# A change to a kernel

A Trainium2 kernel in raw Bass. Each change is traced through the code before it is run; then its result is given, and at the end why.

## The inputs

From the reference program:

~~~python
D_MODEL = 1024
BATCH = 1
SEQ = 1024
DEPTH = 1
GRID_W = 64
CTX_LEN = 256
MIX_W = D_MODEL
GDN_W = MIX_W // 2
GDN_DK = 128
GDN_DV = 128
GDN_HEADS = GDN_W // GDN_DV
SSM_W = MIX_W - GDN_W
SSM_HEADDIM = 64
SSM_HEADS = SSM_W // SSM_HEADDIM
SSM_GROUPS = 2
SSM_STATE = 128
SHORT_CONV = 3
CHUNK = 64
D_FF = ((8 * D_MODEL // 3 + 127) // 128) * 128
FFN_CONV = 3
EPS = 1e-6
GDN_SPLITS = (GDN_HEADS * GDN_DK, GDN_HEADS * GDN_DK, GDN_HEADS * GDN_DV, GDN_W, 2 * GDN_HEADS, 2 * GDN_HEADS)
SSM_SPLITS = (SSM_W, SSM_W, SSM_GROUPS * SSM_STATE, SSM_GROUPS * SSM_STATE, 2 * SSM_HEADS)
IN_DIM = sum(GDN_SPLITS) + sum(SSM_SPLITS)
GDN_CONV_CH = 2 * GDN_HEADS * GDN_DK + GDN_HEADS * GDN_DV
SSM_CONV_CH = SSM_W + 2 * SSM_GROUPS * SSM_STATE
D_RNN = 1024
RNN_BLOCKS = 8
RNN_BLOCK_W = D_RNN // RNN_BLOCKS
CONV_W = 4
LRU_C = 8.0
N_HEADS = 8
QK_NOPE = 128
QK_ROPE = 64
QK_DIM = QK_NOPE + QK_ROPE
V_DIM = 128
Q_LORA = 256
KV_LORA = 256
ROPE_THETA = 10000.0
Q_BLOCK = 128
def setup_inputs(seed=0):
    out = dict(first_inputs(seed))
    for name, value in second_inputs(seed + 1).items():
        if name != "x":
            out[name + "_2"] = value
    return out
def setup_inputs(seed=0):
    import zlib
    import numpy as np
    out = dict(_drawn_inputs(seed))
    spreads = {}
    factors = {'ctx': 3.374,
     'c_ctx': 3.836,
     'gdn_norm_g': 2.763,
     'ssm_conv_b': 3.003,
     'ssm_norm_g': 2.704,
     'ffn_conv_b': 3.46,
     'lru_ba_2': 64.0,
     'lru_bx_2': 38.251,
     'q_norm_g_2': 4.246,
     'kv_norm_g_2': 2.754,
     'qk_norm_q_g_2': 4.05,
     'qk_norm_k_g_2': 4.253,
     'router_bg_2': 18.594,
     'router_be_2': 15.554,
     'conv_b_2': 4.267}
    for name, (base, spread) in spreads.items():
        noise = np.random.default_rng([zlib.crc32(name.encode()), seed]).standard_normal(out[name].shape)
        drawn = base * np.exp(spread * noise) if base else spread * noise
        out[name] = jnp.asarray(drawn.astype(out[name].dtype))
    for name, factor in factors.items():
        out[name] = (out[name] * factor).astype(out[name].dtype)
    return out
~~~

## The kernel

This version passes the check below. Parts that the changes do not touch are left out, as marked.

~~~python
import numpy as np
from contextlib import ExitStack, contextmanager
import concourse.bass as bass
from concourse import mybir
from concourse.alu_op_type import AluOpType as ALU
F32 = mybir.dt.float32
I32 = mybir.dt.int32
U32 = mybir.dt.uint32
ACT = mybir.ActivationFunctionType
AX = mybir.AxisListType
P = 128
BANK = 512
D = 1024
KT = D // P
SEQ, CTX = 1024, 256
NX, NC = SEQ // P, CTX // P
NT = NX + NC
T = SEQ + CTX
EPS = 1e-6
GH, SH, SG = 4, 8, 2
# ... lines 21 to 23 left out
NQKV, NXBC = 12, 8
# ... lines 25 to 27 left out
GRID = 64
# ... lines 29 to 36 left out
_n = 0
# ... lines 38 to 47 left out
_n = 0
# ... lines 49 to 58 left out
class Chain:
    def __init__(self, eng, sem, base=0):
        self.eng, self.sem, self.base, self.n = eng, sem, base, 0
# ... lines 62 to 67 left out
def stage(nc, *names):
    number = next(STAGE_NUMBERS)
    sems = [nc.alloc_semaphore(f"{n}_s{number}") for n in names]
# ... lines 71 to 73 left out
def chunks_of(total, first=0):
    out = [(0, first)] if first else []
    at = first
# ... lines 77 to 80 left out
def load_constants(nc, S, io, tri):
    with stage(nc, "consts_in") as (consts_in,):
        with nc.Block() as block:
            @block.sync
            def _(sp):
# ... lines 86 to 89 left out
                sp.dma_start(S.row[:, :], io["rows"].partition_broadcast(P)).then_inc(consts_in, 16)
                sp.wait_ge(consts_in, 80)
def front(nc, S, io, x_stage, h, high, low, pj):
    GROUP, N_W, N_U, FIRST = BANK, 3, 3, 4
    with ExitStack() as ctx, stage(
# ... lines 95 to 111 left out
        with nc.Block() as block:
            @block.sync
            def _(sp):
                for t in range(NT):
                    src = io["ctx"][t * P:(t + 1) * P, :] if t < NC else io["x"][(t - NC) * P:(t - NC + 1) * P, :]
                    sp.dma_start(rows[:, t, :], src).then_inc(rows_in[t], 16)
# ... lines 118 to 122 left out
                sp.dma_start(pj.raw[:, :, :], io["w_proj"][0]).then_inc(first_in, 16)
                sp.wait_ge(raw_stored, 16)
            @block.tensor
            def _(pe):
# ... lines 127 to 145 left out
                for t in range(NC, NT):
                    pe.wait_ge(rows_in[t], 16)
                    if t - NC >= N_U:
                        pe.wait_ge(raw_taken, t - NC - N_U + 1)
                    turn(t - NC, t).then_inc(raw_turned, 1)
# ... lines 151 to 165 left out
            def _(act):
                c0, e0 = VEC["c"][0], VEC["eps"][0]
                act.wait_ge(cleared, 1)
                nc.scalar.activation(sc[:, :, 0], S.vec[:, c0:c0 + KT], ACT.Silu).then_inc(silu_done, 1)
                nc.scalar.activation(sc[:, :, 1], S.vec[:, c0 + KT:c0 + 2 * KT], ACT.Silu).then_inc(silu_done, 1)
                for t in range(NT):
                    act.wait_ge(rows_in[t], 16)
                    if t >= 2:
                        act.wait_ge(squared, t - 1)
                    nc.scalar.activation(square[:, t % 2, :], rows[:, t, :], ACT.Square, accum_out=ss[:, t:t + 1]).then_inc(squared, 1)
                act.wait_ge(squared, NT)
                nc.scalar.activation(ss[:, :], ss[:, :], ACT.Sqrt, bias=S.vec[:, e0:e0 + 1], scale=1.0 / D).then_inc(rooted, 1)
                act.wait_ge(inverted, 1)
                for t in range(NT):
                    if t >= NC:
                        act.wait_ge(raw_turned, t - NC + 1)
                    nc.scalar.activation(rows[:, t, :], rows[:, t, :], ACT.Copy, scale=ss[:, t:t + 1]).then_inc(scaled, 1)
                    if t == NC:
                        act.wait_ge(raw_taken, NX)
                        act.dma_start(S.xT_dram[:, :, :], x_stage[:, :, CTX:T]).then_inc(raw_stored, 16)
# ... lines 186 to 190 left out
            def _(pool):
# ... lines 192 to 196 left out
                nc.gpsimd.tensor_copy(rounded(pj.high[:, :, :]), pj.raw[:, :, :]).then_inc(w_high_done, 1)
                pool.wait_ge(w_high_done, 2)
                nc.gpsimd.tensor_tensor(rounded(pj.low[:, :, :]), pj.raw[:, :, :], pj.high[:, :, :], ALU.subtract)
# ... lines 200 to 204 left out
            def _(dve):
# ... lines 206 to 208 left out
                for t in range(NC, NT):
                    dve.wait_ge(raw_turned, t - NC + 1)
                    nc.vector.tensor_copy(x_stage[:, :, cols(t)], ps_u[(t - NC) % N_U][:, :, :]).then_inc(raw_taken, 1)
# ... lines 212 to 230 left out
                for t in range(NT):
                    dve.wait_ge(turned, t + 1)
                    which = 1 if t < NC else 0
# ... lines 234 to 240 left out
N_TOK = 14
SLOTS = NT + NC
STEPS = NT
def over(ap, shape):
    return ap.unsqueeze(2).to_broadcast(shape)
# ... lines 246 to 265 stand in the diff
        tile = lambda n, w: ctx.enter_context(nc.sbuf_tensor(f"pj_{n}", [P, KT, w], F32))
        self.ws, self.ws_high, self.ws_low = [tile(f"ws_{n}", 32) for n in ("raw", "high", "low")]
        self.raw, self.high, self.low = [tile(f"first_{n}", P) for n in ("raw", "high", "low")]
def projections(nc, S, io, tri, high, low, pj):
    tiles = projection_tiles()
    MODS, M0 = 4 * KT, 2 * KT
    N, RING = len(tiles), 4
    W2 = T + 3
    pads = [1, 2, 2]
    units = [m for m, t in enumerate(tiles) if t.unit]
    turned = [m for m, t in enumerate(tiles) if t.turns]
    stored = [m for m, t in enumerate(tiles) if t.feat is not None]
    convs = [m for m, t in enumerate(tiles) if t.conv is not None]
    with ExitStack() as ctx, stage(
            nc, "w_in0", "w_in1", "high_taken", "w_split", "chunk_done0", "chunk_done1", "chunk_done2", "free0", "free1",
            "free2", "convolved", "activated", "squared", "summed", "norms_taken", "rooted",
            "turn_done", "turn_free", *[f"feat_out{b}" for b in range(RING)], "tok_out0", "tok_out1", "small_turned", "small_taken", "gates_in",
# ... lines 283 to 286 left out
        (convolved, activated, squared, summed, norms_taken, rooted, turn_done, turn_free) = sems[10:18]
        feat_out, tok_out = sems[18:22], sems[22:24]
# ... lines 289 to 291 left out
        bank = lambda n: ctx.enter_context(nc.psum_tensor(f"pj_{n}", [P, BANK], F32))
        raw_w = [pj.raw, tile("w_raw1", [P, KT, P])]
# ... lines 294 to 297 left out
        raw, con = tile("raw", [P, 2, W2]), tile("con", [P, 2, W2])
        act_t = [tile(f"act{b}", [P, T]) for b in range(RING)]
        sq = tile("sq", [P, T])
        tok = [tile(f"tok{b}", [P, NT, P]) for b in range(2)]
        key_norm, key_inverse = tile("key_norm", [P, GH, NT]), tile("key_inverse", [P, GH, NT])
        sm_rows, sm = tile("small_rows", [32, T]), tile("small_tok", [P, NT, 32])
# ... lines 304 to 314 left out
        turns_before = lambda m: sum(len(tiles[n].turns) for n in range(m))
        uses_before = lambda m, c: 1 + sum(1 for n in range(m) for cc, _, _ in tiles[n].chunks if cc == c)
        count = lambda some, m: sum(1 for n in some if n < m)
        slot_uses = lambda m: sum(1 for n in turned if n < m and count(turned, n) % 2 == count(turned, m) % 2)
        slot_stores = lambda m, b: sum(1 for n in stored if n < m and n % RING == b)
        with nc.Block() as block:
            @block.sync
            def _(sp):
# ... lines 323 to 327 left out
                def load(m):
                    if m >= 3:
                        sp.wait_ge(w_split, m - 2)
                    sp.dma_start(raw_w[m % 2][:, :, :], io["w_proj"][m]).then_inc(w_in[m % 2], 16)
                def store(m):
# ... lines 333 to 340 stand in the diff
                        if t.z is not None:
                            sp.dma_start(S.z_dram[:, t.z, :], tok[b][:, NC:NT, :]).then_inc(tok_out[b], 32)
                        else:
                            sp.dma_start(S.tok_dram[:, t.tok, 0:T], tok[b][:, :, :]).then_inc(tok_out[b], 16)
                            sp.dma_start(S.tok_dram[:, t.tok, T:T + CTX], tok[b][:, 0:NC, :]).then_inc(tok_out[b], 16)
                for m in range(1, N):
# ... lines 347 to 353 left out
                    if m == N - 1:
                        sp.wait_ge(record_done, 1)
                        sp.dma_start(S.small_dram[:, 0:NT, :, :], small[:, :, :, :]).then_inc(gates_out, 16)
                        sp.dma_start(S.small_dram[:, NT:SLOTS, :, :], small[:, 0:NC, :, :]).then_inc(gates_out, 16)
                        sp.wait_ge(rows_taken, n_spans)
                        sp.dma_start(S.rows_dram[:, 0:T], rows[:, :]).then_inc(gates_out, 16)
                        sp.dma_start(S.rows_dram[:, T:T + CTX], rows[:, 0:CTX]).then_inc(gates_out, 16)
# ... lines 361 to 364 left out
                for b in range(RING):
                    sp.wait_ge(feat_out[b], 32 * slot_stores(N, b))
# ... lines 367 to 370 left out
            def _(pool):
                for m in range(1, N):
                    (w_high, w_low), w = parts[m % 2], raw_w[m % 2]
                    pool.wait_ge(w_in[m % 2], 16 * ((m + 1) // 2))
                    if m >= 2:
                        pool.wait_ge(chunk_done[2], m)
                        pool.wait_ge(convolved, count(convs, m - 1))
# ... lines 378 to 381 left out
            def _(pe):
# ... lines 383 to 388 left out
                def turn(m, which):
                    t = tiles[m]
                    for u in which:
                        if u >= len(t.turns):
# ... lines 393 to 400 left out
                        for i, a in enumerate(range(*t.turns[u])):
                            last = nc.tensor.transpose(ps_t[n % 2][:, i * P:(i + 1) * P], act_t[m % RING][:, a * P:(a + 1) * P], S.ident)
                        last.then_inc(turn_done, 1)
                def sums(m, part):
                    if m < 0 or not tiles[m].unit:
# ... lines 406 to 412 stand in the diff
                        last.then_inc(summed, 1)
                def decay_work(step):
                    if step == 0:
                        pe.wait_ge(gates_done, 1)
                        for d in range(2):
# ... lines 418 to 421 left out
                    elif 1 <= step <= n_spans:
                        a0, a1 = spans[step - 1]
                        pe.wait_ge(cols_taken, 1)
                        if step >= 3:
                            pe.wait_ge(rows_taken, step - 2)
                        for a in range(a0, a1):
                            last = nc.tensor.transpose(ps_b[step % 2][0:24, (a - a0) * P:(a - a0 + 1) * P],
                                                       g_cum[:, a, :, :].rearrange("p d h -> p (d h)"), S.ident)
                        last.then_inc(rows_turned, 1)
                for c, at, n in tiles[0].chunks:
                    product(ps[c][0:32, 0:n], ws_high, ws_low, at, n).then_inc(chunk_done[c], 1)
                for m, t in enumerate(tiles):
                    if m >= 1:
                        pe.wait_ge(w_split, m)
                    for i, (c, at, n) in enumerate(t.chunks):
                        pe.wait_ge(free[c], uses_before(m, c))
                        last = product(ps[c][:, 0:n], *parts[m % 2], at, n)
                        last.then_inc(chunk_done[c], 1)
                        if i == 0 and m == 0:
                            pe.wait_ge(free[1], 1)
                            pe.wait_ge(free[2], 1)
# ... lines 443 to 449 stand in the diff
                                turn(m - 2, (0, 1))
                        if c == 2:
                            sums(m - 1, 0)
                            if m >= 2:
# ... lines 454 to 458 left out
            def _(act):
                def taken(m, c):
                    act.wait_ge(chunk_done[c], uses_before(m, c) + 1)
                def keep_turned(m, which):
                    t = tiles[m]
                    b = count(turned, m) % 2
                    for u in which:
                        if u >= len(t.turns):
                            continue
                        n, (a0, a1) = turns_before(m) + u, t.turns[u]
# ... lines 469 to 471 left out
                        if t.conv is not None and 2 * GH <= t.conv < NQKV:
                            act.wait_ge(rooted, 1)
                            for i, a in enumerate(range(a0, a1)):
                                last = nc.scalar.activation(tok[b][:, a, :], ps_t[n % 2][:, i * P:(i + 1) * P], ACT.Copy,
                                                            scale=key_norm[:, t.conv - 2 * GH, a:a + 1])
                        else:
                            last = nc.scalar.activation(tok[b][:, a0:a1, :].rearrange("p a c -> p (a c)"), ps_t[n % 2][:, 0:(a1 - a0) * P],
# ... lines 479 to 483 left out
                def gate_activations():
# ... lines 485 to 487 left out
                    nc.scalar.activation(neg_a[:, :, 0:GH], S.row[:, r0:r0 + 8].rearrange("p (d h) -> p d h", d=2), ACT.Exp)
                    nc.scalar.activation(neg_a[:, :, GH:12], S.row[:, r1:r1 + 16].rearrange("p (d h) -> p d h", d=2),
                                         ACT.Exp).then_inc(act_done, 1)
                    for d in range(2):
                        last = nc.scalar.activation(small[:, :, d, C_BETA:C_BETA + GH], sm[:, :, 8 + 4 * d:12 + 4 * d], ACT.Sigmoid)
                    last.then_inc(act_done, 1)
                act.wait_ge(zeroed, 1)
                act.wait_ge(c_in, 16)
                nc.scalar.activation(c_row[:, :], c_row[:, :], ACT.Silu).then_inc(c_ready, 1)
                for c, at, n in tiles[0].chunks:
                    act.wait_ge(chunk_done[c], 1)
                    nc.scalar.activation(sm_rows[:, at:at + n], ps[c][0:32, 0:n], ACT.Copy).then_inc(free[c], 1)
                for m, t in enumerate(tiles):
                    out = act_t[m % RING]
                    if m >= RING:
                        if tiles[m - RING].feat is not None:
                            act.wait_ge(feat_out[m % RING], 32 * slot_stores(m, m % RING))
                        if tiles[m - RING].turns:
                            act.wait_ge(turn_done, turns_before(m - RING + 1))
                    for c, at, n in t.chunks:
                        taken(m, c)
                        if t.z is not None:
                            last = nc.scalar.activation(out[:, at:at + n], ps[c][:, 0:n], ACT.Silu)
                        else:
                            if count(convs, m - 1):
# ... lines 513 to 519 stand in the diff
                            if m >= 2:
                                keep_turned(m - 2, (0, 1))
                        if c == 2 and m >= 2:
                            keep_turned(m - 2, (2,))
                    if m == 1:
# ... lines 525 to 534 left out
                        act.wait_ge(rows_turned, step)
                        nc.scalar.activation(rows[:, a0 * P:a1 * P], ps_b[step % 2][0:24, 0:(a1 - a0) * P], ACT.Copy).then_inc(rows_taken, 1)
                    if t.z is not None:
                        act.wait_ge(free[2], uses_before(m + 1, 2))
                        act.sem_inc(activated, 1)
# ... lines 540 to 553 stand in the diff
            def _(dve):
                link = Chain(dve, chain)
                tt, stt = nc.vector.tensor_tensor, nc.vector.scalar_tensor_tensor
                link(nc.vector.memset(raw[:, :, :], 0.0))
                dve.sem_inc(zeroed, 1)
                def gate_inputs():
                    r0, r1 = ROW["gdn_dt_bias"][0], ROW["ssm_dt_bias"][0]
                    dve.wait_ge(small_taken, 1)
                    for d in range(2):
                        tt(t_["u"][:, :, d, 0:GH], sm[:, :, 4 * d:4 * d + 4], under(S.row[:, r0 + 4 * d:r0 + 4 * d + 4], NT, GH), ALU.add)
                        link(tt(t_["u"][:, :, d, GH:12], sm[:, :, 16 + 8 * d:24 + 8 * d],
                                under(S.row[:, r1 + 8 * d:r1 + 8 * d + 8], NT, SH), ALU.add))
# ... lines 566 to 592 left out
                def norms():
                    dve.wait_ge(summed, U)
                    by_head = lambda first: ps_sum[:, first * NT:(first + GH) * NT].rearrange("p (h t) -> p h t", t=NT)
                    nc.vector.tensor_scalar(S.query_eps[:, :, :].rearrange("p t h -> p h t"), by_head(0)[:, :, NC:NT], EPS, EPS * P,
# ... lines 597 to 604 left out
                def modulate(i):
                    dve.wait_ge(mod_in[i % 2], 16 * (i // 2 + 1))
                    if i == 0:
                        dve.wait_ge(c_ready, 1)
                    link(tt(w_mod[i % 2][:, :], w_mod[i % 2][:, :], c_row[:, :], ALU.mult))
# ... lines 610 to 625 stand in the diff
                        gates()
                    if m == NORMS:
                        norms()
                    if m == DECAYS:
                        decay_columns()
# ... lines 631 to 652 left out
class DirectionSems:
    def __init__(self, sems):
        self.feat_in, self.rows_in, self.tok_in = sems[0:3], sems[3:5], sems[5:7]
        (self.masked, self.decay_done, self.pool_done, self.prods_done, self.raw_copied, self.bc_copied, self.mixed_done, self.ant_done,
         self.p_done, self.pm_done, self.xx_done, self.x_done, self.xt0_done, self.ks_done, self.r_done, self.y_done, self.y_copied,
         self.z_done, self.z_copied, self.v_done, self.vnew_done, self.new_done, self.state_done, self.qs_taken, self.out_ready,
         self.out_taken, self.yx_ready, self.yx_taken, self.off_ready, self.off_taken, self.hx_ready, self.step_done, self.kept_s,
         self.kept_h) = sems[7:]
class DirectionBuffers:
    def __init__(self, tile, d):
        self.feat = [tile(f"feat{j}{d}", N_FEAT * P) for j in range(3)]
        self.nums = [tile(f"nums{j}{d}", NSMALL) for j in range(3)]
        self.tok = [tile(f"tokp{j}{d}", N_TOK * P) for j in range(2)]
        self.DT = [tile(f"DT{d}{j}", 12 * P) for j in range(2)]
        self.QKT = [tile(f"QKT{d}{j}", GW) for j in range(2)]
        self.ANT = [tile(f"ANT{d}{j}", GW) for j in range(2)]
        self.BC, self.WT = tile(f"BC{d}", SG * P), tile(f"WT{d}", 2 * GW)
        self.XX, self.Pm = tile(f"XX{d}", 2 * GH * SP), tile(f"Pm{d}", GH * SP)
        self.X, self.XT = self.XX[:, 0:GH * SP], self.XX[:, GH * SP:2 * GH * SP]
        self.vnew, self.xde = tile(f"vnew{d}", GW), tile(f"xde{d}", GW)
        self.S, self.H = tile(f"S{d}", GW), tile(f"H{d}", GW)
        self.keptS, self.keptH = tile(f"keptS{d}", GW), tile(f"keptH{d}", GW)
        self.Z = tile(f"Z{d}", GW)
# ... lines 676 to 678 left out
def recurrences(nc, S, acc):
    names = DIRECTION_SEMS
    with ExitStack() as ctx, stage(nc, *[f"{n}_{d}" for d in range(2) for n in names], "chain", "zeroed",
# ... lines 682 to 688 left out
        bank = [[ctx.enter_context(nc.psum_tensor(f"bk{d}{n}", [P, BANK], F32)) for n in "abcd"] for d in range(2)]
# ... lines 690 to 692 left out
        gate_slot = lambda n: NC + GATED_EARLY[n]
# ... lines 694 to 700 left out
        heads = lambda ap: ap.rearrange("p (h c) -> p h c", c=P)
        h64 = lambda ap: ap.rearrange("p (h c) -> p h c", c=SP)
        feat = lambda s, d, n: buf[d].feat[s % 3][:, n * P:(n + 1) * P]
# ... lines 704 to 735 left out
        def load_features(eng, s, d):
            eng.dma_start(heads(buf[d].feat[s % 3][:, :])[:, feats(s), :],
                          S.feat_dram[:, feats(s), cols(s, d)]).then_inc(sem[d].feat_in[s % 3], 16)
# ... lines 739 to 742 left out
        with nc.Block() as block:
            @block.sync
            def _(sp):
                def gate_loads(n):
# ... lines 747 to 749 left out
                    sp.dma_start(heads(gate_z[b]), S.z_dram[:, :, t * P:(t + 1) * P]).then_inc(g_in[b], 16)
                    sp.dma_start(heads(gate_x[b]), S.tok_dram[:, 2 * GH:3 * GH, (NC + t) * P:(NC + t + 1) * P]).then_inc(g_in[b], 16)
# ... lines 752 to 956 left out
            def _(act):
# ... lines 958 to 965 left out
                def raw(s, d):
# ... lines 967 to 972 left out
                def group_raw(s, d):
# ... lines 974 to 978 left out
                    copy(buf[d].BC[:, :], bank[d][1][:, 0:SG * P]).then_inc(sem[d].bc_copied, 1)
# ... lines 980 to 988 left out
                def gate_roots(n):
                    act.wait_ge(y_gated, n + 1)
                    act.wait_ge(o_squared, n + 1)
                    nc.scalar.activation(gate_sq[n % 2], row_y(n), ACT.Square, accum_out=ss_of(n, 4, 1)).then_inc(y_squared, 1)
# ... lines 993 to 1028 left out
            def _(pool):
# ... lines 1030 to 1044 left out
                def mixed(s, d):
# ... lines 1046 to 1058 left out
                    mul(heads(QKT[:, :]), heads(QKT[:, :]), over(num(s, d, C_NBETA, 4), [P, 4, P])).then_inc(sem[d].mixed_done, 1)
                def right_sides(s, d):
# ... lines 1061 to 1063 left out
                    mul(heads(k_tok(s, d)), heads(k_tok(s, d)), over(num(s, d, C_EDB, 4), [P, 4, P])).then_inc(sem[d].pool_done, 1)
# ... lines 1065 to 1068 left out
                def kept_state(s, d):
# ... lines 1070 to 1072 left out
                    mul(heads(B.keptS[:, :]), heads(B.S[:, :]), over(ec(s, d, 12, 4), [P, 4, P])).then_inc(sem[d].kept_s, 1)
# ... lines 1074 to 1078 left out
                def gate_weighted(n):
                    pool.wait_ge(g_in[n % 2], 32 * (n // 2 + 1))
                    mul(h64(gate_x[n % 2]), h64(gate_x[n % 2]), over(S.row[:, d0:d0 + 8], [P, 8, SP])).then_inc(g_weighted, 1)
                def gate_scaled(n):
                    pool.wait_ge(g_inverted, n + 1)
                    pool.wait_ge(o_gated, n + 1)
                    mul(heads(row_o(n)), heads(row_o(n)), over(ss_of(n, 0, 4), [P, 4, P])).then_inc(g_scaled, 1)
# ... lines 1086 to 1305 left out
class Source:
    def __init__(self, high, x, low):
        self.high, self.x, self.low = high, x, low
    def part(self, first, n):
        return Source(self.high[:, 0:n, :], self.x[:, first:first + n, :], self.low[:, first:first + n, :])
def high_parts(nc, act, src, high_done):
    for k in range(src.x.shape[1]):
        nc.scalar.activation(rounded(src.high[:, k, :]), src.x[:, k, :], ACT.Copy).then_inc(high_done, 1)
def low_parts(nc, dve, src, high_done, low_done):
    for k in range(src.x.shape[1]):
        dve.wait_ge(high_done, k + 1)
        nc.vector.tensor_tensor(rounded(src.low[:, k, :]), src.x[:, k, :], src.high[:, k, :], ALU.subtract).then_inc(low_done, 1)
def mix_out(nc, S, io, acc, mix, h, w_first, ff_parts, xT, spare, stream, ps_ff):
    FIRST = SEQ // (2 * P)
    with ExitStack() as ctx, stage(nc, "in0", "in1", "w_in0", "w_in1", "w_high_done", "w_split", "x_weighted", "y_gated", "o_gated", "summed",
# ... lines 1321 to 1331 left out
        raw = [spare[:, 2 + b, :].rearrange("p (k c) -> p k c", c=P) for b in range(2)]
        ff_raw = [spare[:, b, :].rearrange("p (k c) -> p k c", c=P) for b in range(2)]
        middle = lambda c: slice(1, 3) if c == 0 else slice(0, 4, 3)
        part = lambda ap, c: ap.rearrange("p (a c) -> p a c", c=2 * P)[:, middle(c), :]
        pieces = lambda ap: ap.rearrange("p (a c) -> p a c", c=2 * P)
        TURNED = sorted(GATED_EARLY) + [t for t in range(NX) if t not in GATED_EARLY]
# ... lines 1338 to 1342 left out
        sq, y_rows = sqr, [y_row, acc_sq]
# ... lines 1344 to 1348 left out
        heads = lambda ap: ap.rearrange("p (h c) -> p h c", c=P)
# ... lines 1350 to 1353 left out
        with nc.Block() as block:
            @block.sync
            def _(sp):
                def gates(j):
# ... lines 1358 to 1361 left out
                    sp.dma_start(xs[b].rearrange("p (n c) -> p n c", c=P),
                                 S.tok_dram[:, 2 * GH:3 * GH, (NC + t) * P:(NC + t + 1) * P]).then_inc(loaded[b], 16)
                def weights(m):
                    if m >= 2:
                        sp.wait_ge(w_split, m - 1)
                    sp.dma_start(raw[m % 2][:, :, :], feature_tiles(io["w_out"])[:, :, m * P:(m + 1) * P]).then_inc(w_in[m % 2], 16)
# ... lines 1368 to 1403 left out
            def _(pool):
                mul = lambda out, a, b: nc.gpsimd.tensor_tensor(out, a, b, ALU.mult)
                def weighted(j):
                    pool.wait_ge(loaded[j % 2], 32 * (j // 2 + 1))
                    mul(h64(xs[j % 2]), h64(xs[j % 2]), over(S.row[:, d0:d0 + 8], [P, 8, SP])).then_inc(x_weighted, 1)
# ... lines 1409 to 1417 left out
                for c in range(2):
                    for m in range(1, KT):
                        pool.wait_ge(squared, c * KT + m + 1)
# ... lines 1421 to 1497 left out
            def _(act):
                def squares(j):
# ... lines 1500 to 1504 left out
                    nc.scalar.activation(z[j % 2][:, GW:2 * GW], xs[j % 2], ACT.Square, accum_out=ss[:, j % 2, 4:5]).then_inc(summed, 1)
                def roots(j):
                    act.wait_ge(summed, j + 1)
                    for n in range(GH):
                        nc.scalar.activation(ss[:, j % 2, n:n + 1], ss[:, j % 2, n:n + 1], ACT.Sqrt,
                                             bias=S.query_eps[:, TURNED[FIRST + j], n:n + 1], scale=1.0 / P)
# ... lines 1511 to 1518 left out
                def weight_high(m):
                    act.wait_ge(w_in[m % 2], 16 * (m // 2 + 1))
                    nc.scalar.activation(rounded(w[m][0][:, :, :]), raw[m % 2][:, :, :], ACT.Copy).then_inc(w_high_done, 1)
                def square(i):
                    c, m = i // KT, i % KT
                    act.wait_ge(added, i + 1)
                    if m == 0:
                        if c:
                            act.wait_ge(token_sums, 1)
                        nc.scalar.activation(pieces(acc_sq[:, :]), part(xT[:, m, :], c), ACT.Square).then_inc(squared, 1)
                    else:
                        if i >= 2 and m >= 2 or c:
                            act.wait_ge(collected, c * (KT - 1) + m - 1)
                        nc.scalar.activation(pieces(sqr[:, :]), part(xT[:, m, :], c), ACT.Square).then_inc(squared, 1)
# ... lines 1533 to 1535 left out
                def norm_high(c, k):
                    act.wait_ge(t_done, c * KT + k + 1)
                    nc.scalar.activation(rounded(part(h.high[:, k, :], c)), part(h.x[:, k, :], c), ACT.Identity, bias=shift(k)).then_inc(h_high, 1)
# ... lines 1539 to 1561 left out
            def _(dve):
# ... lines 1563 to 1583 left out
                def weight_low(m):
                    dve.wait_ge(w_high_done, m + 1)
                    tt(rounded(w[m][1][:, :, :]), raw[m % 2][:, :, :], w[m][0][:, :, :], ALU.subtract).then_inc(w_split, 1)
# ... lines 1587 to 1643 left out
class Tables:
    def __init__(self, at, first):
        row = lambda n, i: at(f"tables_{n}", [P, SEQ], first + i * SEQ * 4)
        self.rot, self.kr, self.factor = row("rot", 0), row("kr", 1), row("factor", 2)
        self.tok = at("tables_tok", [P, 2 * NX], first + 3 * SEQ * 4)
def feed_forward(nc, S, io, parts, h, hidden, gu, xT, u, spare, stream, ps, tables, w_head, place):
    GATED, sets = 2 * FT, 4
    PARTS = [(0, 8), (8, 7), (15, 7)]
    N = GATED + len(PARTS) * KT
# ... lines 1653 to 1663 left out
        (first, n), m = PARTS[(t - GATED) // KT], (t - GATED) % KT
        return feature_tiles(io["ffn_w_down"][first * P:(first + n) * P, :])[:, :, m * P:(m + 1) * P], n
    with ExitStack() as ctx, stage(nc, "w_in0", "w_in1", "high_taken", "w_split", "tile_done", "free0", "free1", "free2", "free3", "convolved", "activated", "zeroed", "slot_read", "hid_high", "hid_low", "x_in",
# ... lines 1667 to 1678 left out
        raw = [as_weights(spare[:, 1 + b, :]) for b in range(2)]
# ... lines 1680 to 1684 left out
        con = spare[:, 0, :].rearrange("p (r c) -> p r c", c=GRID)
        squares = [gu[:, 8 + i, :] for i in range(4)]
        sums = [gu[:, 12, :], gu[:, 13, :]]
        rot, kr, factor, tok = tables.rot, tables.kr, tables.factor, tables.tok
        ang, k, z, ints = gu[:, 18, :], gu[:, 19, :], gu[:, 21, :], gu[:, 20, :].bitcast(I32)
        lat, sq = spare, place
# ... lines 1691 to 1697 left out
        with nc.Block() as block:
# ... lines 1699 to 1714 left out
            def _(pool):
                def collect(m):
                    for i in range(2):
                        pool.wait_ge(squared, 2 * m + i + 1)
# ... lines 1719 to 1733 left out
                nc.gpsimd.tensor_tensor(sq[:, 1, :], sq[:, 1, :], sq[:, 2, :], ALU.add).then_inc(keys_joined, 1)
            @block.tensor
            def _(pe):
# ... lines 1737 to 1743 left out
                for t in range(N):
                    n = weights(t)[1]
                    part = (t - GATED) // KT
                    src = h if t < GATED else hidden.part(*PARTS[part])
# ... lines 1748 to 1838 left out
            def _(act):
# ... lines 1840 to 1850 left out
                for f in range(FT + 1):
                    if f >= 1:
                        act.wait_ge(convolved, f)
                        nc.scalar.activation(con[:, :, :], con[:, :, :], ACT.Silu, bias=S.vec[:, cb + f - 1:cb + f]).then_inc(activated, 1)
# ... lines 1855 to 1863 left out
                def u_part(m):
                    act.wait_ge(u_formed, m + 1)
                    act.wait_ge(x_out[m], 16)
                    act.wait_ge(squared, 2 * m + 2)
                    nc.scalar.activation(rounded(u.high[:, m, :]), u.x[:, m, :], ACT.Copy).then_inc(u_high, 1)
                for m in range(KT):
# ... lines 1870 to 1873 left out
                    nc.scalar.activation(squares[2 * (m % 2)], xT[:, m, :], ACT.Square).then_inc(squared, 1)
                    nc.scalar.activation(squares[2 * (m % 2) + 1], xT[:, m, :], ACT.Square, scale=S.vec[:, fg + m:fg + m + 1]).then_inc(squared, 1)
                    u_part(m)
                def latent(i):
                    act.wait_ge(tile_done, N + i + 1)
                    rows, out = ROPE if i == 0 else P, lat_ps[i % 2]
                    nc.scalar.activation(halves(sq[0:rows, i, :]), out[0:rows, :, :], ACT.Square).then_inc(lat_squared, 1)
# ... lines 1881 to 1900 left out
            def _(dve):
# ... lines 1902 to 1909 left out
                for f in range(FT):
# ... lines 1911 to 1913 left out
                    for tap in range(9):
# ... lines 1915 to 1920 left out
                        else:
                            stt(con[:, :, :], shifted, weight, con[:, :, :], ALU.mult, ALU.add).then_inc(convolved, 1)
# ... lines 1923 to 2006 left out
def mla_heads(nc, S, io, lat, u, tables, qk, oT, w_head):
    scale, UPH = float(QK) ** -0.5, len(HEAD_UNITS)
    units = [(h, b) for h in range(NH) for b in BLOCK_ORDER]
    rot, kr, tok = tables.rot, tables.kr, tables.tok
    U = len(units)
    with ExitStack() as ctx, stage(
# ... lines 2013 to 2024 left out
        sq = tile("sq", [P, 3, SEQ])
# ... lines 2026 to 2033 left out
        with nc.Block() as block:
# ... lines 2035 to 2041 left out
            def _(pe):
# ... lines 2043 to 2067 left out
                def sums(h, i, first):
                    if i == 0:
                        pe.wait_ge(joined, h + 1)
                    else:
                        pe.wait_ge(squared, 3 * (h + 1))
# ... lines 2073 to 2077 left out
                def scores(u):
                    h, b = units[u]
                    if u % NX == 0:
                        pe.wait_ge(head_ready, h + 1)
                        pe.wait_ge(squared, 3 * (h + 1))
# ... lines 2083 to 2136 left out
            def _(act):
                def head_unit(h, j):
                    kind, c = HEAD_UNITS[j]
                    n = UPH * h + j
                    src = pj[n % 2]
                    if kind in ("q", "k"):
# ... lines 2143 to 2147 left out
                        if c == 1:
                            act.wait_ge(free[n % 2], n // 2 + 1)
                            act.sem_inc(squared, 1)
                    elif kind == "q_rope":
                        act.wait_ge(unit_done, n + 1)
                        nc.scalar.activation(sq[0:ROPE, 1, half(c)], src[0:ROPE, :], ACT.Square).then_inc(rope_squared, 1)
                        if c == 1:
                            act.wait_ge(rope_squared, 2 * (h + 1))
                            act.sem_inc(squared, 1)
# ... lines 2157 to 2186 left out
            def _(pool):
# ... lines 2188 to 2193 left out
                for h in range(NH):
                    for k in (range(2) if h == 1 else range(h, h + 1) if h else ()):
                        scale_u(k)
                    pool.wait_ge(squared, 3 * h + 2)
                    nc.gpsimd.tensor_tensor(sq[0:ROPE, 0, :], sq[0:ROPE, 0, :], sq[0:ROPE, 1, :], ALU.add).then_inc(joined, 1)
            @block.vector
            def _(dve):
# ... lines 2201 to 2204 left out
                def head_unit(h, j):
                    kind, c = HEAD_UNITS[j]
                    n = UPH * h + j
                    src, done = pj[n % 2], free[n % 2]
# ... lines 2209 to 2264 left out
def branch(nc, S, io, u, o, merged, merged_parts, xr, xr_parts, temps, xT, spare, stream, w0):
    w_in2 = feature_tiles(io["w_in_2"])
    G, X, Y, R, W = 0, 2 * KT, 3 * KT, 4 * KT, 6 * KT
    N = 7 * KT
# ... lines 2269 to 2287 left out
    with ExitStack() as ctx, stage(nc, "w_in0", "w_in1", "high_taken", "w_split", "tile_done", "free0", "free1", "o_high_done", "o_low_done",
# ... lines 2289 to 2298 left out
        raw = [spare[:, 1 + b, :].rearrange("p (k c) -> p k c", c=P) for b in range(2)]
# ... lines 2300 to 2303 left out
        ps = [ctx.enter_context(nc.psum_tensor(f"ps_br{b}", [P, 2, BANK], F32)) for b in range(2)]
        ps_lru = ctx.enter_context(nc.psum_tensor("ps_lru", [P, 2, 2 * BANK], F32))
        r, g, a, e2 = [lambda b, i=i: temps[:, 4 * b + i, :] for i in range(4)]
        row = [spare[:, 0, :], spare[:, 3, :]]
# ... lines 2308 to 2317 left out
        with nc.Block() as block:
# ... lines 2319 to 2356 left out
            def _(pe):
# ... lines 2358 to 2422 left out
                for c in range(2):
                    tiles = range(c * NX // 2, (c + 1) * NX // 2)
# ... lines 2425 to 2430 left out
            def _(act):
                def unit(n):
# ... lines 2433 to 2491 left out
            def _(dve):
                tt, stt, ts = nc.vector.tensor_tensor, nc.vector.scalar_tensor_tensor, nc.vector.tensor_scalar
                link = Chain(dve, chain)
                def convolve(m):
                    dve.wait_ge(tile_done, X + m + 1)
                    tap = lambda j: S.vec[:, cw + j * KT + m:cw + j * KT + m + 1]
                    out, src = xr[:, m, :], whole(ps[m % 2][:, :, :])
# ... lines 2499 to 2504 left out
                def unit(n):
# ... lines 2506 to 2577 left out
PAIRS = 48
# ... lines 2579 to 2583 left out
QUARTERS = 4
SEGMENT = D // QUARTERS
SQUARE = P // QUARTERS
def experts(nc, S, io, xT, spare, w0, third):
    E, J, W13 = NE, EPG, KT * 2 * DE
    with ExitStack() as ctx, stage(
# ... lines 2590 to 2606 left out
        ids, table, tok = tile("ids", [P, 2 * NX], I32), tile("table", [P, PAIRS], I32), tile("tok", [P, QUARTERS, PAIRS], U32)
# ... lines 2608 to 2628 left out
        rank, whole, past, first, high = [tile(n, [P, 2 * NX]) for n in ("rank", "whole", "past", "first", "high")]
# ... lines 2630 to 2642 left out
        both, before = rt("both", [P, NX, E]), rt("cum", [P, NX + 1, E])
# ... lines 2644 to 2660 left out
        unit = lambda n: io["exp_w"][n * P:(n + 1) * P, :]
        expert_of = lambda b, a: 4 * (b // 3) + 2 * (b % 3) + a
        with nc.Block() as block:
# ... lines 2664 to 2760 left out
                    nc.tensor.matmul(ps_rank[:, :, :], S.mat[:, MAT["before"], :], both[:, :, :], start=True, stop=False)
# ... lines 2762 to 2866 left out
            def _(dve):
# ... lines 2868 to 3009 left out
                for t in range(NX):
                    dve.wait_ge(tile_in[t], 48)
                    row = h_back[:, t * D:(t + 1) * D]
                    link(stt(row, y_back[t][:, 0:D], gates[:, t:t + 1], row, ALU.mult, ALU.add))
                    stt(row, y_back[t][:, D:2 * D], gates[:, NX + t:NX + t + 1], row, ALU.mult, ALU.add).then_inc(added, 1)
def build_program(nc, io):
    with ExitStack() as ctx:
        dram = lambda n, shape: nc.dram_tensor(n, shape, F32, kind="Internal").ap()
        tile = lambda n, shape, dt=F32: ctx.enter_context(nc.sbuf_tensor(n, shape, dt))
        S = Shared()
        S.mat, S.vec, S.row = tile("mat", [P, NMAT, P]), tile("vec", [P, NVEC]), tile("row", [P, NROW])
        S.lvl = tile("lvl", [P, 2 * LEVELS + 1, SP])
        S.mod, S.fac, S.first_norm = tile("mod", [P, 2, 48]), tile("fac", [P, 3, KT]), tile("first_norm", [P, NX])
        S.query_eps = S.mod[:, 1, 2 * KT:6 * KT].rearrange("p (t h) -> p t h", h=GH)
        S.xT_dram = dram("xT_scratch", (P, KT, SEQ))
        S.z_dram = dram("z_scratch", (P, 2 * GH, SEQ))
        S.feat_dram = dram("feat_scratch", (P, N_FEAT, SLOTS * P))
        S.tok_dram = dram("tok_scratch", (P, N_TOK, SLOTS * P))
        S.small_dram = dram("small_scratch", (P, SLOTS, 2, NSMALL))
        S.rows_dram = dram("rows_scratch", (24, SLOTS * P))
        S.xn_dram = dram("xn_scratch", (SEQ, D))
        S.h_dram = dram("h_scratch", (SEQ, D))
        S.y_dram = dram("y_scratch", (2 * SEQ, D))
        S.ident, S.ones = S.mat[:, MAT["ident"], :], S.mat[:, MAT["ones"], :]
# ... lines 3034 to 3044 left out
        chunks = chunks_of(SEQ)
# ... lines 3046 to 3110 left out
def _layout(a):
# ... lines 3112 to 3134 left out
    for n, (at, w) in VEC.items():
        vecs[:, at:at + w] = vec[n]
    row = {n: f(n).reshape(-1) for n in ("gdn_dt_bias", "ssm_dt_bias", "gdn_A_log", "ssm_A_log", "ssm_D")}
# ... lines 3138 to 3143 left out
    for n, (at, w) in ROW.items():
# ... lines 3145 to 3158 left out
    heads = []
# ... lines 3160 to 3171 left out
def kernel(**inputs):
# ... lines 3173 to 3176 left out
    io = {n[3:-5]: nc.dram_tensor(n, v.shape, mybir.dt.from_np(v.dtype), kind="ExternalInput").ap()
          for n, v in arrays.items()}
    io["out"] = nc.dram_tensor("out_0_dram", (SEQ, D), F32, kind="ExternalOutput").ap()
# ... lines 3180 to 3182 left out
~~~

## The check

Each version is built for the chip and then run in the instruction-level simulator with its race detector on. The run must end, and the outputs must be finite and agree with the reference within bounds. A version can fail by a data race, a semaphore race, a deadlock, NaN or inf, wrong values, a read of memory that it has not written, or a refusal by the build. The simulator fills memory that was never written with NaN and refuses most reads of bytes that still belong to an earlier tile.

## Change 1, to the kernel above

~~~diff
--- before.py
+++ after.py
@@ -246,20 +246,20 @@
 def under(ap, n, m):
     return ap.unsqueeze(1).to_broadcast([P, n, m])
 class ProjectionTile:
-    def __init__(self, conv=None, feat=None, tok=None, unit=False, z=None):
-        self.conv, self.feat, self.tok, self.unit, self.z = conv, feat, tok, unit, z
-        self.chunks = [(0, 0, CTX), (1, CTX, BANK), (2, CTX + BANK, BANK)] if z is None else [(1, CTX, BANK), (2, CTX + BANK, BANK)]
-        first = 0 if z is None else NC
-        self.turns = [(a, min(a + 4, NT)) for a in range(first, NT, 4)] if tok is not None or z is not None else []
+    def __init__(self, conv=None, feat=None, tok=None, unit=False, z=None, context=True):
+        self.conv, self.feat, self.tok, self.unit, self.z, self.context = conv, feat, tok, unit, z, context
+        self.chunks = [(0, 0, CTX), (1, CTX, BANK), (2, CTX + BANK, BANK)] if context else [(1, CTX, BANK), (2, CTX + BANK, BANK)]
+        self.first = 0 if context else NC
+        self.turns = [(a, min(a + 4, NT)) for a in range(self.first, NT, 4)] if tok is not None or z is not None else []
 def projection_tiles():
     heads = range(GH)
-    q = [ProjectionTile(conv=h, feat=h, unit=True) for h in heads]
+    q = [ProjectionTile(conv=h, feat=h, unit=True, context=False) for h in heads]
     k = [ProjectionTile(conv=GH + h, feat=GH + h, tok=h, unit=True) for h in heads]
     v = [ProjectionTile(conv=2 * GH + h, tok=GH + h) for h in heads]
     x = [ProjectionTile(conv=NQKV + h, tok=2 * GH + h) for h in heads]
     b = [ProjectionTile(conv=NQKV + 4 + g, feat=8 + g, tok=12 + g) for g in range(SG)]
-    c = [ProjectionTile(conv=NQKV + 6 + g, feat=10 + g) for g in range(SG)]
-    z = [ProjectionTile(z=m) for m in range(2 * GH)]
+    c = [ProjectionTile(conv=NQKV + 6 + g, feat=10 + g, context=False) for g in range(SG)]
+    z = [ProjectionTile(z=m, context=False) for m in range(2 * GH)]
     return [t for pair in zip(q + k, z) for t in pair] + v + x + b + c
 class FirstWeights:
     def __init__(self, ctx, nc):
@@ -333,8 +333,11 @@
                     t, src = tiles[m], act_t[m % RING]
                     if t.feat is not None:
                         sp.wait_ge(activated, m + 1)
-                        sp.dma_start(S.feat_dram[:, t.feat, 0:T], src[:, :]).then_inc(feat_out[m % RING], 16)
-                        sp.dma_start(S.feat_dram[:, t.feat, T:T + CTX], src[:, 0:CTX]).then_inc(feat_out[m % RING], 16)
+                        if t.context:
+                            sp.dma_start(S.feat_dram[:, t.feat, 0:T], src[:, :]).then_inc(feat_out[m % RING], 16)
+                            sp.dma_start(S.feat_dram[:, t.feat, T:T + CTX], src[:, 0:CTX]).then_inc(feat_out[m % RING], 16)
+                        else:
+                            sp.dma_start(S.feat_dram[:, t.feat, CTX:T], src[:, CTX:T]).then_inc(feat_out[m % RING], 32)
                     if t.turns:
                         b = count(turned, m) % 2
                         sp.wait_ge(turn_free, turns_before(m + 1))
@@ -406,7 +409,8 @@
                         return
                     u = count(units, m)
                     pe.wait_ge(squared, u + 1)
-                    for a in range(part * NT // 2, (part + 1) * NT // 2):
+                    middle = (tiles[m].first + NT) // 2
+                    for a in range(*((tiles[m].first, middle), (middle, NT))[part]):
                         last = nc.tensor.matmul(ps_sum[:, u * NT + a:u * NT + a + 1], sq[:, a * P:(a + 1) * P], S.ones[:, 0:1],
                                                 start=True, stop=True)
                     if part == 1:
@@ -443,7 +447,7 @@
                             for a in range(NT):
                                 last = nc.tensor.transpose(ps_t[0][:, a * 32:(a + 1) * 32], sm_rows[:, a * P:(a + 1) * P], S.ident[0:32, 0:32])
                             last.then_inc(small_turned, 1)
-                        if c == 0:
+                        if i == 0 and t.z is None:
                             sums(m - 2, 1)
                         if c == 1:
                             if m >= 2:
@@ -513,7 +517,7 @@
                                 act.wait_ge(convolved, count(convs, m - 1))
                             last = nc.scalar.activation(raw[:, m % 2, at + pads[c]:at + pads[c] + n], ps[c][:, 0:n], ACT.Copy)
                         last.then_inc(free[c], 1)
-                        if m == 0 and c == 0:
+                        if m == 0 and c == 1:
                             act.wait_ge(small_turned, 1)
                             nc.scalar.activation(sm[:, :, :].rearrange("p t c -> p (t c)"), ps_t[0][:, 0:NT * 32], ACT.Copy).then_inc(small_taken, 1)
                         if c == 1:
@@ -540,14 +544,15 @@
                         continue
                     act.wait_ge(convolved, count(convs, m + 1))
                     bias = 0.0 if t.conv < NQKV else S.vec[:, VEC["ssm_conv_b"][0] + t.conv - NQKV:VEC["ssm_conv_b"][0] + t.conv - NQKV + 1]
-                    nc.scalar.activation(out[:, 0:CTX], con[:, m % 2, 1:1 + CTX], ACT.Silu, bias=bias)
+                    if t.context:
+                        nc.scalar.activation(out[:, 0:CTX], con[:, m % 2, 1:1 + CTX], ACT.Silu, bias=bias)
                     nc.scalar.activation(out[:, CTX:T], con[:, m % 2, CTX + 2:T + 2], ACT.Silu, bias=bias).then_inc(activated, 1)
                     if t.unit:
                         u = count(units, m)
                         act.wait_ge(activated, m + 1)
                         if u >= 1:
                             act.wait_ge(summed, u)
-                        nc.scalar.activation(sq[:, :], out[:, :], ACT.Square).then_inc(squared, 1)
+                        nc.scalar.activation(sq[:, t.first * P:T], out[:, t.first * P:T], ACT.Square).then_inc(squared, 1)
                 for m in (N - 2, N - 1):
                     keep_turned(m, (0, 1, 2))
             @block.vector
@@ -610,16 +615,17 @@
                     nc.vector.reduce_sum(S.mod[:, 0, M0 + i:M0 + i + 1], w_mod[i % 2][:, :], AX.X).then_inc(mod_used, 1)
                 for m, t in enumerate(tiles):
                     if t.conv is not None:
-                        for c in range(3):
+                        for c, _at, _n in t.chunks:
                             dve.wait_ge(free[c], uses_before(m + 1, c))
                         if m >= 2:
                             dve.wait_ge(activated, m - 1)
                         at, n = (VEC["gdn_conv_w"][0] + t.conv, NQKV) if t.conv < NQKV else (VEC["ssm_conv_w"][0] + t.conv - NQKV, NXBC)
                         tap = lambda j: S.vec[:, at + j * n:at + j * n + 1]
-                        row, out = raw[:, m % 2, :], con[:, m % 2, 1:W2 - 1]
-                        link(nc.vector.tensor_scalar(out, row[:, 1:W2 - 1], tap(1), None, ALU.mult))
-                        link(stt(out, row[:, 0:W2 - 2], tap(0), out, ALU.mult, ALU.add))
-                        stt(out, row[:, 2:W2], tap(2), out, ALU.mult, ALU.add).then_inc(convolved, 1)
+                        a = 1 if t.context else CTX + 2
+                        row, out = raw[:, m % 2, :], con[:, m % 2, a:W2 - 1]
+                        link(nc.vector.tensor_scalar(out, row[:, a:W2 - 1], tap(1), None, ALU.mult))
+                        link(stt(out, row[:, a - 1:W2 - 2], tap(0), out, ALU.mult, ALU.add))
+                        stt(out, row[:, a + 1:W2], tap(2), out, ALU.mult, ALU.add).then_inc(convolved, 1)
                     if m == 0:
                         gate_inputs()
                     if m == 2:
~~~

### Trace

1. The hunks, in order.
   - `ProjectionTile` gains `context`. `chunks` and the new `first` follow it, and q, c and z pass `context=False`.
   - The feature store for tiles without context becomes one DMA of `CTX:T` with an increment of 32 on `feat_out`.
   - `sums` splits its range at `(first + NT) // 2`, writing columns of `ps_sum`.
   - The second half of `sums` is issued on `i == 0 and t.z is None` instead of `c == 0`.
   - The ACT copy of `sm` moves from `c == 0` to `c == 1` of tile 0.
   - The context SiLU is conditional, and the square covers `first * P:T`.
   - The DVE convolution waits on the tile's own chunks and starts at column `a`.

2. Tile order. `zip(q + k, z)` gives q at m = 0, 2, 4, 6, z at the odd m from 1 to 15, and k at 8, 10, 12, 14. Then v is 16 to 19, x 20 to 23, b 24 and 25, c 26 and 27, so N = 28. `tiles[0]` is q0, whose chunks are now `(1, 256, 512)` and `(2, 768, 512)`. Chunk `(0, 0, 256)` is gone from it.

3. Who else reads `tiles[0].chunks`? Two loops that the diff leaves as they are. On PE: `for c, at, n in tiles[0].chunks: product(ps[c][0:32, 0:n], ws_high, ws_low, at, n)`. On ACT: `nc.scalar.activation(sm_rows[:, at:at + n], ps[c][0:32, 0:n], ACT.Copy).then_inc(free[c], 1)`. These compute the 32 small gate rows for every token, context included. Before the change they ran over c = 0, 1, 2. Now they run over c = 1, 2, so ACT writes `sm_rows[:, 256:768]` and `sm_rows[:, 768:1280]`. Columns 0 to 255 get no product and no copy.

4. Are columns 0 to 255 of `sm_rows` read? In PE's tile loop at m = 0, i = 0, the chunk is c = 1. `pe.wait_ge(free[c], uses_before(m, c))` needs free[1] >= 1, which the small copy gives. After the product come `pe.wait_ge(free[1], 1)` and `pe.wait_ge(free[2], 1)`, both met by the two small copies. Then `for a in range(NT)` transposes `sm_rows[:, a * P:(a + 1) * P]`, with NT = 10. Trips a = 0 and a = 1 read columns 0 to 127 and 128 to 255, which nothing printed has written. Trips a = 2 to 9 read written data.

5. Could some other line fill them? `sm_rows` is `tile("small_rows", [32, T])`, opened for this stage. The only printed writer before these transposes is the ACT copy. The first DVE work is `nc.vector.memset(raw[:, :, :], 0.0)`, on another tile. Any initialiser among the omitted lines is unseen, and the passing version needed none because all three chunks covered T = 1280. The bytes are therefore fresh or left from an earlier stage's tensor. The simulator objects to either.

6. Does the semaphore arithmetic also break? `uses_before(m, c)` is 1 plus earlier uses, and that 1 stands for the small product. The first tile with chunk 0 is k0, m = 8. There `uses_before(8, 0)` = 1, since no tile from 0 to 7 uses c = 0, so PE waits for free[0] >= 1. The small copy no longer increments free[0]. The next increment is ACT's copy of k0's own chunk 0, which waits `chunk_done[0]` >= 2 while PE has made none. PE and ACT then stand for ever. This is a second certain fault, eight tiles later than step 4.

7. Does anything stop PE before the transposes? ACT's small copies need `chunk_done[1]` and `chunk_done[2]` >= 1, which the two small products supply. The first-tile product uses `parts[0]`, as before. Nothing printed blocks there, so the read in step 4 is reached.

8. The moved `sm` copy. At m = 0, c = 1, ACT waits `chunk_done[1]` >= 2, copies, increments free[1], then waits `small_turned`. PE increments that after its chunk-1 product and transposes, needing only free[1] and free[2] >= 1 from the small copies. There is no cycle. With the old condition `c == 0`, tile 0 would never have taken `sm`, so the move itself is consistent.

9. Feature store. A q tile makes one DMA with an increment of 32 where two made 16 each, and the waits `32 * slot_stores(...)` still agree. The Trainium skill's DMA page says the sequencer adds the excess over 16, so only the full 32 shows that the data landed, and ACT waits for the full 32. The context columns of q and c in `feat_dram` stay unwritten. `load_features` picks `feats(s)`, whose definition is omitted, so nothing is concluded there.

10. Sums. For q, `first` = 2 and `middle` = 6, giving 2 to 5 and 6 to 9. For k, 0 to 4 and 5 to 9. Part 0 of q0 is issued at m = 1, c = 2, and part 1 at m = 2, i = 0. The square writes columns 256 to 1279 for q, exactly what these matmuls read. The printed query read of `ps_sum` is `by_head(0)[:, :, NC:NT]`, which skips the two unwritten columns of each head.

11. Convolution. W2 = 1283 and `a` = 258 for tiles without context. Output is columns 258 to 1281. The taps read from 257, a zeroed pad, to 1282, a zeroed pad, and raw data sits at 258 to 1281. The SiLU reads `con[258:1282]`, the same range. DVE waits for free[1] and free[2], the chunks that q writes. These shapes close.

12. Ranking. Two faults share one cause: the small projection borrowed q0's chunk list. The transpose of unwritten `sm_rows` columns comes at tile 0 on every schedule, while the wait on free[0] is reached only at tile 8. The forecast is a refused read of unwritten or stale bytes. If the simulator let that read through, the run would hang at m = 8 instead.

Verdict before the run: it reads memory that it has not written, or goes out of bounds (chance of passing: 2 in 100).

### Result

The version deadlocked.

~~~text
DeadlockException: Deadlock detected!
simulate(): machine quiescent with 40 timeline(s) still parked — deadlock:
  core 0 I-1529: parked on SemWait { wait: SyncWait { sync_type: semaphore, id: 107, ant_name: Some("free0_s2"), wait_mode: sem_ge_imm, wait_value: Some(1), wait_reg: None }, receive_overhead_ns: 29 }
  core 0 I-1546: parked on DeviceA
~~~

## Trying a fix

Step 6 found this fault: `free0_s2` with wait value 1 is PE's `free[0]` at k0, m = 8, where `uses_before(8, 0)` is 1 and no small copy of chunk 0 has raised it. The second parked entry, I-1546, is cut. The transposes also lost their implied `free[0]` wait.

~~~diff
--- before.py
+++ after.py
@@ -277,4 +277,5 @@
     stored = [m for m, t in enumerate(tiles) if t.feat is not None]
     convs = [m for m, t in enumerate(tiles) if t.conv is not None]
+    small_chunks = [(0, 0, CTX), (1, CTX, BANK), (2, CTX + BANK, BANK)]
     with ExitStack() as ctx, stage(
             nc, "w_in0", "w_in1", "high_taken", "w_split", "chunk_done0", "chunk_done1", "chunk_done2", "free0", "free1",
@@ -433,5 +434,5 @@
                                                        g_cum[:, a, :, :].rearrange("p d h -> p (d h)"), S.ident)
                         last.then_inc(rows_turned, 1)
-                for c, at, n in tiles[0].chunks:
+                for c, at, n in small_chunks:
                     product(ps[c][0:32, 0:n], ws_high, ws_low, at, n).then_inc(chunk_done[c], 1)
                 for m, t in enumerate(tiles):
@@ -443,5 +444,5 @@
                         last.then_inc(chunk_done[c], 1)
                         if i == 0 and m == 0:
-                            pe.wait_ge(free[1], 1)
+                            pe.wait_ge(free[0], 1)
                             pe.wait_ge(free[2], 1)
                             for a in range(NT):
@@ -499,5 +500,5 @@
                 act.wait_ge(c_in, 16)
                 nc.scalar.activation(c_row[:, :], c_row[:, :], ACT.Silu).then_inc(c_ready, 1)
-                for c, at, n in tiles[0].chunks:
+                for c, at, n in small_chunks:
                     act.wait_ge(chunk_done[c], 1)
                     nc.scalar.activation(sm_rows[:, at:at + n], ps[c][0:32, 0:n], ACT.Copy).then_inc(free[c], 1)
~~~

The small projection again covers all 1280 columns and raises `chunk_done[0]` and `free[0]` once, so k0's waits for 2 and 1 can be met. The transposes wait for `free[0]` and `free[2]`; q0's own product already waited for `free[1]`. No buffer is added. The remaining risk is an unseen reader, such as `feats(s)` or a left-out part of `norms`, touching the context columns that q and c no longer write. That is the main doubt. Chance of passing: 82 in 100.

The patched version passed the check.

The pass bears out the restored chunk-0 product, copy and counts; it was not run on a chip. This cures the fault, and q, c and z still skip their context columns. The swap of `pe.wait_ge(free[1], 1)` for `free[0]` was not tested alone, so no run shows that it is needed: ACT issues the `free[0]` copy before the `free[2]` copy, for which PE waits too. A second copy of the three-chunk list now stands beside the one in `ProjectionTile`.

## Why change 1 failed

The code decides: a wait must be met by increments that do not themselves depend on that wait. The constant `1 +` in `uses_before` stands for the small use, so the small projection has to visit each chunk index once, whatever q0 skips. A chip would hang as well, since no hardware event supplies the count. Before change 1, q0's list held all three chunks, which protected both loops.

The trace in hindsight. Step 6 has the real cause with the right numbers. The error is step 5, "The simulator objects to either", carried into the ranking of step 12. It assumed that a transpose over unwritten `sm_rows` columns stops the run. The stated check refuses most, not all, reads of bytes that still belong to an earlier tile, and nothing printed shows that it refuses this one. The run did not halt at that transpose: it went on to the wait at tile 8. The wait of step 6 can never be met, so it ends any run that goes on past tile 0, and the ranking had to weigh that certainty above an unproved halt.

The unwritten read of step 4 is a real fault of the failing version, with the same root. The patched version does not have it: ACT's loop over `small_chunks` writes `sm_rows[:, 0:256]`.

The figures in steps 9 to 11 hold: `feat_out` by 32, `middle` 6 for q, and convolution columns 258 to 1281.

To carry over. When a change shortens a list stored on one item, find every loop that borrows that list for other work, and recount the semaphores whose thresholds carry a constant for it, such as the `1 +` here. A read of unwritten bytes ranks before a certain hang only if the stated check halts the run before the hang, at that read or at a later read of what it passed on.
